# A change to a kernel

A Trainium2 kernel in Tile for eight cores. Each change is traced through the code before it is run; then its result is given, and at the end why.

## The inputs

From the reference program:

~~~python
D_MODEL = 1024
BATCH = 1
SEQ = 1024
DEPTH = 2
N_POOL_LAYERS = DEPTH // 2
N_ATTN_LAYERS = DEPTH - N_POOL_LAYERS
POOL_WINDOWS = (2, 4, 8, 16)
N_POOL_GROUPS = len(POOL_WINDOWS)
POOL_GROUP_WIDTH = D_MODEL // N_POOL_GROUPS
HEAD_DIM = 64
N_HEADS = D_MODEL // HEAD_DIM
Q_BLOCK = 128
ATTN_SCALE = HEAD_DIM ** -0.5
NEG_BIG = -1e30
N_GROUPS = 4
EXPERTS_PER_GROUP = 4
N_EXPERTS = N_GROUPS * EXPERTS_PER_GROUP
TOP_K = 2
D_EXPERT = D_MODEL // 4
EPS = 1e-6
kernel_name = "yoco_pool_fox_hmoe_trunk"
_drawn_inputs = setup_float32
def setup_float32(seed: int = 0) -> dict:
    key = jax.random.key(0)
    ks = jax.random.split(key, 21)
    f32 = jnp.float32
    D = D_MODEL
    HD_ALL = N_HEADS * HEAD_DIM
    GW = POOL_GROUP_WIDTH
    def nrm(k, shape, fan_in):
        return jax.random.normal(k, shape, f32) * fan_in ** -0.5
    def gain(k, shape):
        return 1.0 + 0.02 * jax.random.normal(k, shape, f32)
    return {
        "x": jax.random.normal(ks[0], (BATCH, SEQ, D), f32),
        "mix_norm": gain(ks[1], (DEPTH, D)),
        "ffn_norm": gain(ks[2], (DEPTH, D)),
        "pool_w": nrm(ks[3], (N_POOL_LAYERS, N_POOL_GROUPS, GW, GW), GW),
        "pool_scale": 0.5 + 0.05 * jax.random.normal(ks[4], (N_POOL_LAYERS, D), f32),
        "kv_norm": gain(ks[5], (D,)),
        "w_k": nrm(ks[6], (D, HD_ALL), D),
        "w_v": nrm(ks[7], (D, HD_ALL), D),
        "w_f": nrm(ks[8], (D, N_HEADS), D),
        "b_f": 2.0 + 0.5 * jax.random.normal(ks[9], (N_HEADS,), f32),
        "w_q": nrm(ks[10], (N_ATTN_LAYERS, D, HD_ALL), D),
        "w_o": nrm(ks[11], (N_ATTN_LAYERS, HD_ALL, D), HD_ALL),
        "router_g": nrm(ks[12], (DEPTH, D, N_GROUPS), D),
        "router_g_b": 0.01 * jax.random.normal(ks[13], (DEPTH, N_GROUPS), f32),
        "router_e": nrm(ks[14], (DEPTH, D, N_EXPERTS), D),
        "router_e_b": 0.01 * jax.random.normal(ks[15], (DEPTH, N_EXPERTS), f32),
        "w_gate": nrm(ks[16], (DEPTH, N_EXPERTS, D, D_EXPERT), D),
        "w_up": nrm(ks[17], (DEPTH, N_EXPERTS, D, D_EXPERT), D),
        "w_down": nrm(ks[18], (DEPTH, N_EXPERTS, D_EXPERT, D), D_EXPERT),
        "final_norm": gain(ks[19], (D,)),
    }
def setup_float32(seed=0):
    import zlib
    import numpy as np
    out = dict(_drawn_inputs(seed))
    spreads = {}
    factors = {'kv_norm': 3.462, 'router_g_b': 4.47, 'router_e_b': 3.584, 'final_norm': 2.836}
    for name, (base, spread) in spreads.items():
        noise = np.random.default_rng([zlib.crc32(name.encode()), seed]).standard_normal(out[name].shape)
        drawn = base * np.exp(spread * noise) if base else spread * noise
        out[name] = __import__('jax').numpy.asarray(drawn.astype(out[name].dtype))
    for name, factor in factors.items():
        out[name] = (out[name] * factor).astype(out[name].dtype)
    return out
def setup_inputs():
    return {k: jnp.asarray(v).astype(jnp.bfloat16) for k, v in setup_float32(0).items()}
~~~

## The kernel

This version passes the check below. Lines that stand in the diff are not repeated here, as marked.

~~~python
import numpy as np
import ml_dtypes
from concourse import mybir
import concourse.bass as bass
BF = mybir.dt.bfloat16
F32 = mybir.dt.float32
A = mybir.AluOpType
ACTF = mybir.ActivationFunctionType
AX = mybir.AxisListType
G = [list(range(8))]
EPS = 1e-6
# ... lines 12 to 23 stand in the diff
    tri_strict = (p[:, None] < p[None, :]).astype(np.float32)
    tri_incl = (p[:, None] <= p[None, :]).astype(np.float32)
    mask_qk = np.where(p[None, :] > p[:, None], NEG, 0.0)
# ... lines 27 to 34 stand in the diff
        for g, w in enumerate((2, 4, 8, 16)):
            for t in range(128):
                gt = c * 128 + t
                cnt = min(gt + 1, w)
                for s in range(gt - cnt + 1, gt + 1):
                    if s >= c * 128:
                        band[c, s - c * 128, g, t] += 1.0 / cnt
                    else:
                        bandh[c, s - (c * 128 - 16), g, t] += 1.0 / cnt
                band[c, t, g, t] -= 1.0
    return cb, cf, band.reshape(8 * 128, 512), bandh.reshape(8 * 16, 512)
def kernel(tc, ins, outs):
    nc = tc.nc
    bf = ml_dtypes.bfloat16
    cb_np, cf_np, band_np, bandh_np = _consts()
    cb_d = nc.inline_tensor(cb_np.astype(bf), name="cb_tab")
    cf_d = nc.inline_tensor(cf_np.astype(np.float32), name="cf_tab")
    band_d = nc.inline_tensor(band_np.astype(bf), name="band_tab")
    bandh_d = nc.inline_tensor(bandh_np.astype(bf), name="bandh_tab")
    pid = nc.sync.partition_id()
    with tc.sbuf_pool(name="cst", bufs=1) as cst, tc.sbuf_pool(name="wk", bufs=1) as wk, \
            tc.sbuf_pool(name="wp", bufs=2) as wp, \
            tc.psum_pool(name="psb", bufs=2) as psb, tc.psum_pool(name="psm", bufs=4) as psm:
        def sb(shape, dt, name, tag=None):
            return wk.tile(shape, dt, name=name, tag=tag or name)
        def mid(dt=F32, shape=None):
            return psm.tile(shape or ([128, 512] if dt == F32 else [128, 1024]), dt, name="mid", tag="mid")
        def big():
            return psb.tile([128, 1024], F32, name="big", tag="big")
        xs = sb([128, 1024], BF, "xs")
        xh = sb([16, 1024], BF, "xh")
        xrows = ins["x"].rearrange("b s d -> (b s) d")
        nc.sync.dma_start(out=xs[:], in_=xrows[bass.ds(pid * 128, 128), :])
        hst = nc.sync.snap(((pid + 7) % 8) * 128 + 112)
        nc.sync.dma_start(out=xh[:], in_=xrows[bass.ds(hst, 16), :])
        bnd = cst.tile([128, 4, 128], BF, name="bnd")
# ... lines 71 to 123 stand in the diff
        kin = sb([128, 8, 128], BF, "kin")
        qin = sb([128, 8, 128], BF, "qin")
        vin = sb([128, 8, 128], BF, "vin")
        lin = sb([128, 8, 2], F32, "lin")
        oin = sb([128, 8, 128], BF, "oin")
# ... lines 129 to 146 stand in the diff
        gps = mid(BF)
# ... lines 148 to 159 stand in the diff
        def a2a(o, i, pat="R p S f -> S p R f", repeat=False, sizes=None):
            s = cc.sems[nsem[0]]
            nsem[0] += 1
# ... lines 163 to 215 stand in the diff
            nc.vector.tensor_scalar(out=pen[:], in0=lg[:, 0:4], scalar1=gmax[:], scalar2=NEG, op0=A.is_lt, op1=A.mult)
            em = sb([128, 16], F32, "em")
            nc.vector.tensor_tensor(out=em[:].rearrange("p (a b) -> p a b", a=4), in0=lg[:, 4:20].rearrange("p (a b) -> p a b", a=4),
                                    in1=pen[:].unsqueeze(2).broadcast_to([128, 4, 4]), op=A.add)
            top = sb([128, 8], F32, "top")
            nc.vector.max(out=top[:], in_=em[:])
            sel = sb([128, 16], BF, "sel")
            nc.vector.tensor_scalar(out=sel[:], in0=em[:], scalar1=top[:, 1:2], scalar2=None, op0=A.is_ge)
            pps = mid()
            nc.tensor.matmul(pps[:, 0:16], lhsT=tri_s, rhs=sel[:], start=True, stop=True)
            posx = sb([128, 16], F32, "posx")
            nc.vector.scalar_tensor_tensor(out=posx[:], in0=pps[:, 0:16], scalar=1.0, in1=sel[:], op0=A.add, op1=A.mult)
            posr = posx[:].rearrange("p (r j) -> p r j", j=2)
            P = sb([128, 2, 2, 8, 16], BF, "P")
            for j in range(2):
                nc.vector.tensor_tensor(out=P[:, j], in0=iota, in1=posr[:, :, j].unsqueeze(1).unsqueeze(3).broadcast_to([128, 2, 8, 16]), op=A.is_equal)
            ngm = sb([128, 1], F32, "ngm")
            nc.gpsimd.tensor_scalar(out=ngm[:], in0=gmax[:], scalar1=-1.0, scalar2=None, op0=A.mult)
            gex = sb([128, 4], F32, "gex")
            gsum = sb([128, 1], F32, "gsum")
            nc.scalar.activation(gex[:], lg[:, 0:4], ACTF.Exp, bias=ngm[:], accum_out=gsum[:])
            nv0 = sb([128, 1], F32, "nv0")
            nc.gpsimd.tensor_scalar(out=nv0[:], in0=top[:, 0:1], scalar1=-1.0, scalar2=None, op0=A.mult)
            eex = sb([128, 16], F32, "eex")
            nc.scalar.activation(eex[:], em[:], ACTF.Exp, bias=nv0[:])
            gat = sb([128, 16], F32, "gat")
            esum = sb([128, 1], F32, "esum")
            nc.vector.tensor_tensor_reduce(out=gat[:], in0=eex[:], in1=sel[:], scale=1.0, scalar=0.0, op0=A.mult, op1=A.add, accum_out=esum[:])
            den = sb([128, 1], F32, "den")
            nc.vector.tensor_tensor(out=den[:], in0=esum[:], in1=gsum[:], op=A.mult)
            nc.vector.reciprocal(den[:], den[:])
            nc.vector.tensor_scalar(out=gat[:], in0=gat[:], scalar1=den[:], scalar2=None, op0=A.mult)
            for j in range(2):
                xsrc = sb([128, 8, 8, CAP], BF, f"xsrc{j}")
                for kp in range(4):
                    xp = mid()
                    for kk in range(2):
                        k = 2 * kp + kk
                        nc.tensor.matmul(xp[:, kk * 256:kk * 256 + 256], lhsT=hn[:, k * 128:(k + 1) * 128],
                                         rhs=P[:, j].rearrange("p a b c -> p (a b c)"), start=True, stop=True)
                    for kk in range(2):
                        k = 2 * kp + kk
                        src = xp[:, kk * 256:kk * 256 + 256].rearrange("p (s r q) -> p s r q", s=2, r=8)
                        dst = xsrc[:, :, k, :].rearrange("p r (s q) -> p s r q", s=2)
                        if kk == 0:
                            nc.scalar.activation(dst, src, ACTF.Copy, scale=gc[:, 2 + l, k:k + 1])
                        else:
                            nc.vector.tensor_scalar(out=dst, in0=src, scalar1=gc[:, 2 + l, k:k + 1], scalar2=None, op0=A.mult)
                a2a(xin[l][j][:].rearrange("p r k s -> p r (k s)"), xsrc[:].rearrange("p r k s -> p r (k s)"))
            gps2 = mid(BF)
            gr_ = gat[:].rearrange("p (r j) -> p r j", j=2)
            for j in range(2):
                Pg = sb([128, 2, 8, 16], BF, f"Pg{j}")
                nc.gpsimd.tensor_tensor(out=Pg[:], in0=P[:, j], in1=gr_[:, :, j].unsqueeze(1).unsqueeze(3).broadcast_to([128, 2, 8, 16]), op=A.mult)
                for s in range(2):
                    nc.tensor.transpose(gps2[:, (2 * j + s) * 128:(2 * j + s + 1) * 128], Pg[:, s].rearrange("p r q -> p (r q)"), ident)
            GT = sb([128, 4, 128], BF, "GT")
            nc.vector.tensor_copy(GT[:].rearrange("p a b -> p (a b)"), gps2[:, 0:512])
            for j in range(2):
                wg, wu, wd = experts[j]
                x_ = xin[l][j]
                hh = sb([128, 2, 2, 8, 16], BF, f"hh{j}")
                for f in range(2):
                    gp = mid()
                    up = mid()
                    for k in range(8):
                        nc.tensor.matmul(gp[:, 0:256], lhsT=wg[:, k, f * 128:(f + 1) * 128], rhs=x_[:, :, k, :], start=k == 0, stop=k == 7)
                    for k in range(8):
                        nc.tensor.matmul(up[:, 0:256], lhsT=wu[:, k, f * 128:(f + 1) * 128], rhs=x_[:, :, k, :], start=k == 0, stop=k == 7)
                    sil = wp.tile([128, 256], F32, name="sil", tag="sil")
                    nc.scalar.activation(sil[:], gp[:, 0:256], ACTF.Silu)
                    v4 = lambda t: t.rearrange("p (r s q) -> p r s q", r=8, s=2)
                    nc.vector.tensor_tensor(out=hh[:, f].rearrange("p s r q -> p r s q"), in0=v4(up[:, 0:256]), in1=v4(sil[:]), op=A.mult)
                ysrc = sb([128, 2, 1024], BF, "ysrc", f"xsrc{j}")
                for s in range(2):
                    yp = big()
                    for f in range(2):
                        lh = hh[:, f, s].rearrange("p r q -> p (r q)")
                        for n in range(2):
                            nc.tensor.matmul(yp[:, 512 * n:512 * n + 512], lhsT=lh, rhs=wd[:, f, 512 * n:512 * n + 512], start=f == 0, stop=f == 1)
                    nc.scalar.activation(ysrc[:, s, 0:512], yp[:, 0:512], ACTF.Copy)
                    nc.vector.tensor_copy(ysrc[:, s, 512:1024], yp[:, 512:1024])
                a2a(yin[l][j][:].rearrange("p s d -> p (s d)"), ysrc[:].rearrange("p s d -> p (s d)"), pat="R (S a) d -> S (R a) d", sizes={"a": 16})
            cp = big()
            for j in range(2):
                for s in range(2):
                    for n in range(2):
                        nc.tensor.matmul(cp[:, 512 * n:512 * n + 512], lhsT=GT[:, 2 * j + s], rhs=yin[l][j][:, s, 512 * n:512 * n + 512],
                                         start=(j == 0 and s == 0), stop=(j == 1 and s == 1))
# ... lines 305 to 313 stand in the diff
            nc.vector.tensor_tensor(out=dst[:], in0=tp[:].rearrange("p (a b) -> p a b", a=8),
                                    in1=gc[:, vec, :].unsqueeze(2).broadcast_to([128, 8, 128]), op=A.mult)
        fps = mid()
        nc.tensor.matmul(fps[:, 0:16], lhsT=onesb[0:1, :], rhs=fbias[:], start=True, stop=False)
        for k in range(8):
            nc.tensor.matmul(fps[:, 0:16], lhsT=hTk[:, k], rhs=wf[:, k], start=False, stop=k == 7)
        z = sb([128, 16], F32, "z")
        nc.vector.tensor_copy(z[:], fps[:, 0:16])
        za = sb([128, 16], F32, "za")
        nc.scalar.activation(za[:], z[:], ACTF.Abs)
        nc.scalar.activation(za[:], za[:], ACTF.Exp, scale=-1.0)
        nc.scalar.activation(za[:], za[:], ACTF.Ln, bias=1.0)
        lf = sb([128, 8, 2], F32, "lf")
        zr = z[:].rearrange("p (s e) -> p s e", e=2)
        zar = za[:].rearrange("p (s e) -> p s e", e=2)
        for e in range(2):
            nc.vector.scalar_tensor_tensor(out=lf[:, :, 1 - e], in0=zr[:, :, e], scalar=0.0, in1=zar[:, :, e], op0=A.min, op1=A.subtract)
        a2a(lin[:], lf[:])
        def projT(wt, src, dst, scale):
            for hf in range(2):
                pp = mid()
                for s in range(4):
                    for k in range(8):
                        nc.tensor.matmul(pp[:, s * 128:(s + 1) * 128], lhsT=wt[:, k, (4 * hf + s) * 128:(4 * hf + s + 1) * 128], rhs=src[:, k], start=k == 0, stop=k == 7)
                nc.scalar.activation(dst[:, 4 * hf:4 * hf + 4].rearrange("p a b -> p (a b)"), pp[:], ACTF.Copy, scale=scale)
        ksrc = sb([128, 8, 128], BF, "ksrc")
        projT(wkk, hTk, ksrc, 1.0)
        a2a(kin[:], ksrc[:])
        qsrc = sb([128, 8, 128], BF, "qsrc")
        projT(wqq, hTq, qsrc, 0.125)
        a2a(qin[:], qsrc[:])
        vsrc = sb([128, 8, 128], BF, "vsrc")
        vp = big()
        for n in range(2):
            for k in range(8):
                nc.tensor.matmul(vp[:, 512 * n:512 * n + 512], lhsT=hTk[:, k], rhs=wvv[:, k, 512 * n:512 * n + 512], start=k == 0, stop=k == 7)
# ... lines 350 to 359 stand in the diff
        nc.gpsimd.memset(fq[:], 0.0)
# ... lines 361 to 449 stand in the diff
        invf = rms_inv(h, "fin")
        fo = sb([128, 1024], BF, "fo", "hn")
        nc.vector.scalar_tensor_tensor(out=fo[:], in0=h[:], scalar=invf[:], in1=fgb[:], op0=A.mult, op1=A.mult)
        a2a(fin[:], fo[:], pat="R p f -> S p R f", repeat=True)
        cctx.__exit__(None, None, None)
        nc.sync.dma_start(out=outs[0][0].rearrange("(r p) d -> p r d", p=128), in_=fin[:])
~~~

## The check

Each version is built for the chip and then run in the instruction-level simulator with its race detector on. The run must end, and the outputs must be finite and agree with the reference within bounds. A version can fail by a data race, a semaphore race, a deadlock, NaN or inf, wrong values, a read of memory that it has not written, or a refusal by the build. The simulator fills memory that was never written with NaN and refuses most reads of bytes that still belong to an earlier tile. Tile gives a tile its slot at its first write; tiles of one tag take their slots in the order in which the code first writes them, while other ready work may be reordered; a deadlock over slots is found when the kernel is built.

## Change 1, to the kernel above

~~~diff
--- before.py
+++ after.py
@@ -12,12 +12,7 @@
 CAP = 32
 NEG = -1e30
 def input_shard_spec():
-    e = ("core_a", "core_b", "hbm")
-    return {
-        "w_gate": (None, e, None, None),
-        "w_up": (None, e, None, None),
-        "w_down": (None, e, None, None),
-    }
+    return {}
 def _consts():
     p = np.arange(128)
     ident = np.eye(128)
@@ -27,8 +22,11 @@
     mask_kq = np.where(p[:, None] > p[None, :], NEG, 0.0)
     iota = np.zeros((128, 2, 8, 16), np.float32)
     iota[:] = (np.arange(2)[:, None, None] * 16 + np.arange(16)[None, None, :]) + 1.0
-    cb = np.concatenate([ident, tri_strict, mask_qk, mask_kq, np.ones((128, 128))], axis=1)
-    cf = np.concatenate([tri_incl, np.ones((128, 128)), iota.reshape(128, 256)], axis=1)
+    blk = np.zeros((128, 2, 128))
+    blk[64:, 0] = 1.0
+    blk[:64, 1] = 1.0
+    cb = np.concatenate([ident, tri_strict, mask_qk, mask_kq, np.ones((128, 128)), blk.reshape(128, 256)], axis=1)
+    cf = np.concatenate([tri_incl, np.ones((128, 128)), iota.reshape(128, 256), ident], axis=1)
     band = np.zeros((8, 128, 4, 128), np.float32)
     bandh = np.zeros((8, 16, 4, 128), np.float32)
     for c in range(8):
@@ -71,53 +69,57 @@
         bndh = cst.tile([16, 4, 128], BF, name="bndh")
         nc.sync.dma_start(out=bnd[:], in_=band_d[bass.ds(pid * 128, 128), :].rearrange("p (g t) -> p g t", g=4))
         nc.sync.dma_start(out=bndh[:], in_=bandh_d[bass.ds(pid * 16, 16), :].rearrange("p (g t) -> p g t", g=4))
-        cb = cst.tile([128, 5, 128], BF, name="cb")
-        nc.scalar.dma_start(out=cb[:], in_=cb_d[:, :].rearrange("p (a b) -> p a b", a=5))
-        cf = cst.tile([128, 512], F32, name="cf")
-        nc.scalar.dma_start(out=cf[:], in_=cf_d[:, :])
-        ident, tri_s, mqk, mkq, onesb = (cb[:, i] for i in range(5))
-        tri_f, ones_f = cf[:, 0:128], cf[:, 128:256]
-        iota = cf[:, 256:512].rearrange("p (s r q) -> p s r q", s=2, r=8)
-        pw = cst.tile([128, 4, 2, 256], BF, name="pw")
-        nc.scalar.dma_start(out=pw[:], in_=ins["pool_w"][0].rearrange("g (k p) d -> p g k d", p=128))
-        psc = cst.tile([128, 1024], BF, name="psc")
-        nc.scalar.dma_start(out=psc[:], in_=ins["pool_scale"][0:1, :].broadcast_to([128, 1024]))
-        fgb = cst.tile([128, 1024], BF, name="fgb")
+        cb = cst.tile([128, 7, 128], BF, name="cb")
         gr = cst.tile([40, 128], BF, name="gr")
         nc.scalar.dma_start(out=gr[0:16, :], in_=ins["mix_norm"].rearrange("l (k p) -> (l k) p", p=128))
         nc.scalar.dma_start(out=gr[16:32, :], in_=ins["ffn_norm"].rearrange("l (k p) -> (l k) p", p=128))
         nc.scalar.dma_start(out=gr[32:40, :], in_=ins["kv_norm"].rearrange("(k p) -> k p", p=128))
+        nc.scalar.dma_start(out=cb[:], in_=cb_d[:, :].rearrange("p (a b) -> p a b", a=7))
+        ident, tri_s, mqk, mkq, onesb = (cb[:, i] for i in range(5))
+        pw = cst.tile([128, 4, 2, 256], BF, name="pw")
+        nc.sync.dma_start(out=pw[:], in_=ins["pool_w"][0].rearrange("g (k p) d -> p g k d", p=128))
+        psc = cst.tile([128, 1024], BF, name="psc", tag="psc")
+        nc.sync.dma_start(out=psc[:], in_=ins["pool_scale"][0:1, :].broadcast_to([128, 1024]))
+        cf = cst.tile([128, 640], F32, name="cf")
+        nc.sync.dma_start(out=cf[:], in_=cf_d[:, :])
+        tri_f, ones_f, ident_f = cf[:, 0:128], cf[:, 128:256], cf[:, 512:640]
+        iota = cf[:, 256:512].rearrange("p (s r q) -> p s r q", s=2, r=8)
         rw = cst.tile([128, 2, 8, 20], BF, name="rw")
-        rbias = cst.tile([1, 2, 20], BF, name="rbias")
-        for l in range(2):
-            nc.scalar.dma_start(out=rw[:, l, :, 0:4], in_=ins["router_g"][l].rearrange("(k p) e -> p k e", p=128))
-            nc.scalar.dma_start(out=rw[:, l, :, 4:20], in_=ins["router_e"][l].rearrange("(k p) e -> p k e", p=128))
-            nc.scalar.dma_start(out=rbias[:, l, 0:4], in_=ins["router_g_b"][l:l + 1, :])
-            nc.scalar.dma_start(out=rbias[:, l, 4:20], in_=ins["router_e_b"][l:l + 1, :])
-        wf = cst.tile([128, 8, 16], BF, name="wf")
-        nc.scalar.dma_start(out=wf[:], in_=ins["w_f"].rearrange("(k p) e -> p k e", p=128))
-        fbias = cst.tile([1, 16], BF, name="fbias")
-        nc.scalar.dma_start(out=fbias[:], in_=ins["b_f"].rearrange("(o e) -> o e", o=1))
+        rbias = cst.tile([128, 2, 20], BF, name="rbias")
+        def load_router(l):
+            nc.sync.dma_start(out=rw[:, l, :, 0:4], in_=ins["router_g"][l].rearrange("(k p) e -> p k e", p=128))
+            nc.sync.dma_start(out=rw[:, l, :, 4:20], in_=ins["router_e"][l].rearrange("(k p) e -> p k e", p=128))
+            nc.sync.dma_start(out=rbias[:, l, 0:4], in_=ins["router_g_b"][l:l + 1, :].broadcast_to([128, 4]))
+            nc.sync.dma_start(out=rbias[:, l, 4:20], in_=ins["router_e_b"][l:l + 1, :].broadcast_to([128, 16]))
+        load_router(0)
         def load_experts(l):
             t = {}
             for j in range(2):
                 g = wk.tile([128, 8, 256], BF, name="eg", tag=f"eg{j}")
                 u = wk.tile([128, 8, 256], BF, name="eu", tag=f"eu{j}")
                 d = wk.tile([128, 2, 1024], BF, name="ed", tag=f"ed{j}")
-                nc.sync.dma_start(out=g[:], in_=ins["w_gate"][l, j].rearrange("(k p) f -> p k f", p=128))
-                nc.sync.dma_start(out=u[:], in_=ins["w_up"][l, j].rearrange("(k p) f -> p k f", p=128))
-                nc.sync.dma_start(out=d[:], in_=ins["w_down"][l, j].rearrange("(k p) f -> p k f", p=128))
+                eid = bass.ds(eids[j], 1)
+                nc.sync.dma_start(out=g[:], in_=ins["w_gate"][l, eid].rearrange("e (k p) f -> p (e k) f", p=128))
+                nc.sync.dma_start(out=u[:], in_=ins["w_up"][l, eid].rearrange("e (k p) f -> p (e k) f", p=128))
+                nc.sync.dma_start(out=d[:], in_=ins["w_down"][l, eid].rearrange("e (k p) f -> p (e k) f", p=128))
                 t[j] = (g, u, d)
             return t
+        eids = [nc.sync.snap(pid * 2), nc.sync.snap(pid * 2 + 1)]
         def load_sq(ap, tag):
             t = wk.tile([128, 8, 1024], BF, name="sq", tag=tag)
             for c in range(4):
                 nc.sync.dma_start(out=t[:, 2 * c:2 * c + 2], in_=ap[256 * c:256 * c + 256].rearrange("(k p) f -> p k f", p=128))
             return t
         experts0 = load_experts(0)
+        wf = cst.tile([128, 8, 16], BF, name="wf")
+        nc.sync.dma_start(out=wf[:], in_=ins["w_f"].rearrange("(k p) e -> p k e", p=128))
+        fbias = cst.tile([1, 16], BF, name="fbias")
+        nc.sync.dma_start(out=fbias[:], in_=ins["b_f"].rearrange("(o e) -> o e", o=1))
         wkk = load_sq(ins["w_k"], "sqk")
         wqq = load_sq(ins["w_q"][0], "sqq")
         wvv = load_sq(ins["w_v"], "sqv")
+        load_router(1)
+        fgb = cst.tile([128, 1024], BF, name="fgb", tag="psc")
         nc.sync.dma_start(out=fgb[:], in_=ins["final_norm"].rearrange("(o e) -> o e", o=1).broadcast_to([128, 1024]))
         xin = [[sb([128, 8, 8, CAP], BF, f"xin{l}{j}") for j in range(2)] for l in range(2)]
         yin = [[sb([128, 2, 1024], BF, f"yin{l}{j}") for j in range(2)] for l in range(2)]
@@ -129,18 +131,20 @@
         fin = sb([128, 8, 1024], BF, "fin")
         shared = [t[:] for l in range(2) for t in xin[l] + yin[l]] + [kin[:], qin[:], vin[:], lin[:], oin[:], fin[:]]
         sumsq_junk = sb([128, 1024], BF, "junk")
-        eps_t = cst.tile([128, 1], F32, name="eps_t")
-        nc.vector.memset(eps_t[:], EPS)
+        wz = cst.tile([128, 512], BF, name="wz")
+        nc.vector.memset(wz[:], 0.0)
+        wps = mid()
+        for _ in range(14):
+            nc.tensor.matmul(wps[:], lhsT=wz[:, 0:128], rhs=wz[:], start=True, stop=True)
         mhalf = cst.tile([128, 1], F32, name="mhalf")
         nc.gpsimd.memset(mhalf[:], -0.5)
         def rms_inv(src, name, parts=128):
             ss = sb([parts, 2], F32, name + "ss")
-            nc.scalar.activation(sumsq_junk[0:parts, 0:512], src[:, 0:512], ACTF.Square, accum_out=ss[:, 0:1])
+            nc.scalar.activation(sumsq_junk[0:parts, 0:512], src[:, 0:512], ACTF.Square, scale=1.0 / 32, accum_out=ss[:, 0:1])
             nc.vector.tensor_tensor_reduce(out=sumsq_junk[0:parts, 512:1024], in0=src[:, 512:1024], in1=src[:, 512:1024],
-                                           scale=1.0, scalar=0.0, op0=A.mult, op1=A.add, accum_out=ss[:, 1:2])
+                                           scale=1.0 / 1024, scalar=0.0, op0=A.mult, op1=A.add, accum_out=ss[:, 1:2])
             ms = sb([parts, 1], F32, name + "ms")
-            nc.gpsimd.tensor_tensor(out=ms[:], in0=ss[:, 0:1], in1=ss[:, 1:2], op=A.add)
-            nc.gpsimd.tensor_scalar(out=ms[:], in0=ms[:], scalar1=1.0 / 1024, scalar2=EPS, op0=A.mult, op1=A.add)
+            nc.gpsimd.tensor_scalar(out=ms[:], in0=ss[:, 0:1], scalar1=ss[:, 1:2], scalar2=EPS, op0=A.add, op1=A.add)
             inv = sb([parts, 1], F32, name + "inv")
             nc.gpsimd.tensor_tensor(out=inv[:], in0=ms[:], in1=mhalf[0:parts], op=A.pow)
             return inv
@@ -148,12 +152,10 @@
         nc.tensor.transpose(gps[:, 0:40], gr[:], ident[0:40, 0:40])
         gc = cst.tile([128, 5, 8], F32, name="gc")
         nc.vector.tensor_copy(gc[:].rearrange("p a b -> p (a b)"), gps[:, 0:40])
-        rwg = cst.tile([128, 2, 8, 20], BF, name="rwg")
-        for l in range(2):
-            nc.gpsimd.tensor_tensor(out=rwg[:, l], in0=rw[:, l], in1=gc[:, 2 + l, :].unsqueeze(2).broadcast_to([128, 8, 20]), op=A.mult)
-        pw2 = pw
-        for k in range(2):
-            nc.gpsimd.tensor_tensor(out=pw2[:, :, k], in0=pw[:, :, k], in1=psc[:].rearrange("p (g d) -> p g d", g=4), op=A.mult)
+        rwg0 = cst.tile([128, 8, 20], F32, name="rwg0")
+        nc.gpsimd.tensor_tensor(out=rwg0[:], in0=rw[:, 0], in1=gc[:, 2, :].unsqueeze(2).broadcast_to([128, 8, 20]), op=A.mult)
+        rwg1 = cst.tile([128, 8, 20], BF, name="rwg1")
+        nc.gpsimd.tensor_tensor(out=rwg1[:], in0=rw[:, 1], in1=gc[:, 3, :].unsqueeze(2).broadcast_to([128, 8, 20]), op=A.mult)
         cctx = tc.collective(replica_groups=G, shared_outs=shared, sems=14)
         cc = cctx.__enter__()
         nsem = [0]
@@ -163,53 +165,74 @@
             kw = {"repeat": pat} if repeat else {"rearrange": pat}
             inc = cc.remote_dma_broadcast_einops(o, i, remote_sem=s, sizes=sizes, **kw)
             cc.wait_inc(s, inc, acquire=[o])
+        fl3 = lambda t: t[:].rearrange("p a b -> p (a b)")
         inv0 = rms_inv(xs, "n0")
         invh = rms_inv(xh, "n0h", 16)
-        nc.vector.tensor_scalar(out=bnd[:].rearrange("p a b -> p (a b)"), in0=bnd[:].rearrange("p a b -> p (a b)"), scalar1=inv0[:], scalar2=None, op0=A.mult)
-        nc.vector.tensor_scalar(out=bndh[:].rearrange("p a b -> p (a b)"), in0=bndh[:].rearrange("p a b -> p (a b)"), scalar1=invh[:], scalar2=None, op0=A.mult)
-        dT = sb([128, 8, 128], BF, "dT", "hT")
+        bhi = sb([128, 4, 128], BF, "bhi", "pT0")
+        blo = sb([128, 4, 128], BF, "blo", "pT1")
+        bhh = sb([16, 4, 128], BF, "bhh", "pT2")
+        nc.vector.tensor_scalar(out=fl3(bhi), in0=fl3(bnd), scalar1=inv0[:], scalar2=None, op0=A.mult)
+        nc.vector.scalar_tensor_tensor(out=fl3(blo), in0=fl3(bnd), scalar=inv0[:], in1=fl3(bhi), op0=A.mult, op1=A.subtract)
+        nc.gpsimd.tensor_scalar(out=fl3(bhh), in0=fl3(bndh), scalar1=invh[:], scalar2=None, op0=A.mult)
+        dTh = sb([128, 8, 128], BF, "dTh", "hT")
+        dTl = sb([128, 8, 128], BF, "dTl", "hTq")
         for half in range(2):
             dps = mid()
             for kk in range(4):
                 k = half * 4 + kk
                 o = dps[:, kk * 128:(kk + 1) * 128]
-                nc.tensor.matmul(o, lhsT=xs[:, k * 128:(k + 1) * 128], rhs=bnd[:, k // 2], start=True, stop=False)
-                nc.tensor.matmul(o, lhsT=xh[:, k * 128:(k + 1) * 128], rhs=bndh[:, k // 2], start=False, stop=True)
+                nc.tensor.matmul(o, lhsT=xs[:, k * 128:(k + 1) * 128], rhs=bhi[:, k // 2], start=True, stop=False)
+                nc.tensor.matmul(o, lhsT=xs[:, k * 128:(k + 1) * 128], rhs=blo[:, k // 2], start=False, stop=False)
+                nc.tensor.matmul(o, lhsT=xh[:, k * 128:(k + 1) * 128], rhs=bhh[:, k // 2], start=False, stop=True)
             for kk in range(4):
                 k = half * 4 + kk
                 o = dps[:, kk * 128:(kk + 1) * 128]
-                if k % 2:
-                    nc.scalar.activation(dT[:, k], o, ACTF.Copy, scale=gc[:, 0, k:k + 1])
-                else:
-                    nc.vector.tensor_scalar(out=dT[:, k], in0=o, scalar1=gc[:, 0, k:k + 1], scalar2=None, op0=A.mult)
+                nc.scalar.activation(dTh[:, k], o, ACTF.Copy, scale=gc[:, 0, k:k + 1])
+                nc.vector.scalar_tensor_tensor(out=dTl[:, k], in0=o, scalar=gc[:, 0, k:k + 1], in1=dTh[:, k], op0=A.mult, op1=A.subtract)
         yps = big()
-        for g in range(4):
-            for k in range(2):
-                nc.tensor.matmul(yps[:, g * 256:(g + 1) * 256], lhsT=dT[:, 2 * g + k], rhs=pw2[:, g, k], start=k == 0, stop=k == 1)
         h = sb([128, 1024], F32, "h")
         for s in range(2):
+            for g in (2 * s, 2 * s + 1):
+                for i, dT in enumerate((dTh, dTl)):
+                    for k in range(2):
+                        nc.tensor.matmul(yps[:, g * 256:(g + 1) * 256], lhsT=dT[:, 2 * g + k], rhs=pw[:, g, k], start=(i == 0 and k == 0), stop=(i == 1 and k == 1))
             sl = slice(512 * s, 512 * s + 512)
-            nc.vector.tensor_tensor(out=h[:, sl], in0=yps[:, sl], in1=xs[:, sl], op=A.add)
-        def normT(name):
+            nc.vector.tensor_tensor(out=h[:, sl], in0=yps[:, sl], in1=psc[:, sl], op=A.mult)
+            nc.vector.tensor_tensor(out=h[:, sl], in0=h[:, sl], in1=xs[:, sl], op=A.add)
+        def norm_hn(name):
             inv = rms_inv(h, name)
             hn = sb([128, 1024], BF, "hn")
             nc.scalar.activation(hn[:, 0:512], h[:, 0:512], ACTF.Copy, scale=inv[:])
             nc.vector.tensor_scalar(out=hn[:, 512:1024], in0=h[:, 512:1024], scalar1=inv[:], scalar2=None, op0=A.mult)
+            return inv, hn
+        def transposes(hn):
             tp = mid(BF)
             for k in range(8):
                 nc.tensor.transpose(tp[:, k * 128:(k + 1) * 128], hn[:, k * 128:(k + 1) * 128], ident)
-            return hn, tp
+            return tp
         def moe(l, experts):
-            hn, tp = normT(f"f{l}")
-            hT = sb([128, 8, 128], BF, "hT")
-            nc.scalar.activation(hT[:, 0:4].rearrange("p a b -> p (a b)"), tp[:, 0:512], ACTF.Copy)
-            nc.vector.tensor_copy(hT[:, 4:8].rearrange("p a b -> p (a b)"), tp[:, 512:1024])
+            lg = sb([128, 20], F32, "lg")
             lps = mid()
-            nc.tensor.matmul(lps[:, 0:20], lhsT=onesb[0:1, :], rhs=rbias[:, l], start=True, stop=False)
-            for k in range(8):
-                nc.tensor.matmul(lps[:, 0:20], lhsT=hT[:, k], rhs=rwg[:, l, k], start=False, stop=k == 7)
-            lg = sb([128, 20], F32, "lg")
-            nc.vector.tensor_copy(lg[:], lps[:, 0:20])
+            if l == 0:
+                tpf = big()
+                for k in range(8):
+                    nc.tensor.transpose(tpf[:, k * 128:(k + 1) * 128], h[:, k * 128:(k + 1) * 128], ident_f)
+                inv, hn = norm_hn("f0")
+                hT = sb([128, 8, 128], F32, "hT32", "xsrc0")
+                nc.scalar.activation(fl3(hT)[:, 0:512], tpf[:, 0:512], ACTF.Copy)
+                nc.vector.tensor_copy(fl3(hT)[:, 512:1024], tpf[:, 512:1024])
+                for k in range(8):
+                    nc.tensor.matmul(lps[:, 0:20], lhsT=hT[:, k], rhs=rwg0[:, k], start=k == 0, stop=k == 7)
+                nc.vector.scalar_tensor_tensor(out=lg[:], in0=lps[:, 0:20], scalar=inv[:], in1=rbias[:, l], op0=A.mult, op1=A.add)
+            else:
+                inv, hn = norm_hn("f1")
+                tp = transposes(hn)
+                hT = sb([128, 8, 128], BF, "hT")
+                nc.scalar.activation(fl3(hT)[:, 0:512], tp[:, 0:512], ACTF.Copy)
+                nc.vector.tensor_copy(fl3(hT)[:, 512:1024], tp[:, 512:1024])
+                for k in range(8):
+                    nc.tensor.matmul(lps[:, 0:20], lhsT=hT[:, k], rhs=rwg1[:, k], start=k == 0, stop=k == 7)
+                nc.vector.tensor_tensor(out=lg[:], in0=lps[:, 0:20], in1=rbias[:, l], op=A.add)
             gmax = sb([128, 1], F32, "gmax")
             nc.vector.tensor_reduce(out=gmax[:], in_=lg[:, 0:4], axis=AX.X, op=A.max)
             pen = sb([128, 4], F32, "pen")
@@ -305,9 +328,51 @@
             for n in range(2):
                 sl = slice(512 * n, 512 * n + 512)
                 nc.vector.tensor_tensor(out=h[:, sl], in0=cp[:, sl], in1=h[:, sl], op=A.add)
+            overflow(l, hn, sel, posx, gat)
+        def overflow(l, hn, sel, posx, gat):
+            nps = mid()
+            nc.tensor.matmul(nps[:, 0:16], lhsT=onesb, rhs=sel[:], start=True, stop=True)
+            cnt = sb([1, 16], mybir.dt.int32, "cnt")
+            nc.vector.tensor_copy(cnt[:], nps[0:1, 0:16])
+            cmx = sb([1, 1], mybir.dt.int32, "cmx")
+            nc.vector.tensor_reduce(out=cmx[:], in_=nps[0:1, 0:16], axis=AX.X, op=A.max)
+            over = nc.values_load(cmx[0:1, 0:1], min_val=0, max_val=128)
+            with tc.If(over > CAP):
+                go = sb([128, 16], F32, "go")
+                nc.vector.scalar_tensor_tensor(out=go[:], in0=posx[:], scalar=CAP + 0.5, in1=gat[:], op0=A.is_gt, op1=A.mult)
+                tp = transposes(hn)
+                hTg = sb([128, 8, 128], BF, "hTg", "hT")
+                nc.vector.tensor_tensor(out=hTg[:], in0=tp[:].rearrange("p (a b) -> p a b", a=8),
+                                        in1=gc[:, 2 + l, :].unsqueeze(2).broadcast_to([128, 8, 128]), op=A.mult)
+                for e in range(16):
+                    ce = nc.values_load(cnt[0:1, e:e + 1], min_val=0, max_val=128)
+                    with tc.If(ce > CAP):
+                        op = big()
+                        for f in range(2):
+                            g = sb([128, 8, 128], BF, "fbg", "pT0")
+                            u = sb([128, 8, 128], BF, "fbu", "pT1")
+                            d = sb([128, 1024], BF, "fbd", "pT2")
+                            fs = slice(128 * f, 128 * f + 128)
+                            nc.sync.dma_start(out=g[:], in_=ins["w_gate"][l, e, :, fs].rearrange("(k p) f -> p k f", p=128))
+                            nc.sync.dma_start(out=u[:], in_=ins["w_up"][l, e, :, fs].rearrange("(k p) f -> p k f", p=128))
+                            nc.sync.dma_start(out=d[:], in_=ins["w_down"][l, e, fs, :])
+                            gp = mid()
+                            for i, w in enumerate((g, u)):
+                                for k in range(8):
+                                    nc.tensor.matmul(gp[:, 128 * i:128 * i + 128], lhsT=w[:, k], rhs=hTg[:, k], start=k == 0, stop=k == 7)
+                            sil = wp.tile([128, 256], F32, name="sil", tag="sil")
+                            nc.scalar.activation(sil[:, 0:128], gp[:, 0:128], ACTF.Silu)
+                            ho = sb([128, 128], BF, "ho", "ho")
+                            nc.vector.tensor_tensor(out=ho[:], in0=gp[:, 128:256], in1=sil[:, 0:128], op=A.mult)
+                            for n in range(2):
+                                nc.tensor.matmul(op[:, 512 * n:512 * n + 512], lhsT=ho[:], rhs=d[:, 512 * n:512 * n + 512], start=f == 0, stop=f == 1)
+                        for n in range(2):
+                            sl = slice(512 * n, 512 * n + 512)
+                            nc.vector.scalar_tensor_tensor(out=h[:, sl], in0=op[:, sl], scalar=go[:, e:e + 1], in1=h[:, sl], op0=A.mult, op1=A.add)
         moe(0, experts0)
         experts1 = load_experts(1)
-        _, tp = normT("a1")
+        _, hn1 = norm_hn("a1")
+        tp = transposes(hn1)
         hTk = sb([128, 8, 128], BF, "hTk", "hT")
         hTq = sb([128, 8, 128], BF, "hTq")
         for dst, vec in ((hTk, 4), (hTq, 1)):
@@ -350,10 +415,11 @@
             nc.vector.tensor_copy(vsrc[:, 4 * n:4 * n + 4].rearrange("p a b -> p (a b)"), vp[:, 512 * n:512 * n + 512])
         a2a(vin[:], vsrc[:])
         woo = load_sq(ins["w_o"][0], "sqq")
-        KA = sb([128, 8, 128], BF, "KA")
-        KB = sb([128, 8, 128], BF, "KB")
-        QA = sb([128, 8, 128], BF, "QA")
-        QB = sb([128, 8, 128], BF, "QB")
+        flat = fl3
+        Kt = [sb([128, 8, 128], BF, f"Kt{e}") for e in range(2)]
+        Qt = [sb([128, 8, 128], BF, f"Qt{e}") for e in range(2)]
+        hd = [slice(64, 128), slice(0, 64)]
+        ag = [slice(0, 64), slice(64, 128)]
         fk = sb([128, 8, 128], BF, "fk")
         fq = sb([128, 8, 128], BF, "fq")
         nc.gpsimd.memset(fk[:], 0.0)
@@ -361,89 +427,141 @@
         for b0 in (0, 64):
             nc.gpsimd.memset(fk[:, :, b0 + 3:b0 + 5], 1.0)
             nc.gpsimd.memset(fq[:, :, b0:b0 + 3], 1.0)
-        qa0 = big()
-        for b in range(8):
-            nc.tensor.matmul(qa0[:, b * 128:(b + 1) * 128], lhsT=fq[:, b], rhs=ident, start=True, stop=True)
-        flat = lambda t: t[:].rearrange("p a b -> p (a b)")
-        nc.vector.tensor_copy(flat(QB)[0:64], qa0[0:64])
-        nc.scalar.activation(flat(QA)[64:128], qa0[64:128], ACTF.Copy)
-        nc.vector.tensor_copy(KA[0:64], kin[0:64])
-        nc.gpsimd.tensor_copy(KB[64:128], kin[64:128])
-        nc.vector.tensor_copy(QA[0:64], qin[0:64])
-        nc.gpsimd.tensor_copy(QB[64:128], qin[64:128])
-        va = sb([128, 8, 192], BF, "va")
-        nc.gpsimd.memset(va[:, :, 64:128], 1.0)
-        nc.vector.tensor_copy(va[:, :, 0:64], vin[:, :, 0:64])
-        nc.gpsimd.tensor_copy(va[:, :, 128:192], vin[:, :, 64:128])
+        va = sb([128, 8, 2, 66], BF, "va")
+        nc.gpsimd.memset(va[:, :, :, 64:66], 1.0)
         Fp = mid()
         nc.tensor.matmul(Fp[:, 0:16], lhsT=tri_f, rhs=lin[:].rearrange("p a b -> p (a b)"), start=True, stop=False)
         for r in range(7):
             for r2 in range(r + 1, 8):
                 nc.tensor.matmul(Fp[:, 2 * r2:2 * r2 + 2], lhsT=ones_f, rhs=lin[:, r], start=False, stop=(r == 6))
+        Fv = Fp[:, 0:16].rearrange("p (r e) -> p r e", e=2)
         Fr = sb([128, 8, 2], F32, "Fr")
-        Fv = Fp[:, 0:16].rearrange("p (r e) -> p r e", e=2)
-        nc.vector.tensor_scalar(out=Fr[:], in0=Fv, scalar1=-1.0, scalar2=None, op0=A.mult)
+        Fn = sb([128, 8, 2], F32, "Fn")
+        nc.vector.tensor_scalar(out=Fn[:], in0=Fv, scalar1=-1.0, scalar2=None, op0=A.mult)
+        prev = Fn
         for i in range(3):
-            hi = sb([128, 8, 2], BF, f"fhi{i}")
-            nc.vector.tensor_copy(hi[:], Fr[:])
-            for e in range(2):
-                nc.vector.tensor_copy(fk[:, :, 64 * e + i:64 * e + i + 1], hi[:, :, e:e + 1])
+            dst = fk[:].rearrange("p r (e c) -> p r e c", e=2)[:, :, :, i]
+            nc.vector.tensor_copy(dst, prev[:])
             if i < 2:
-                nc.vector.tensor_tensor(out=Fr[:], in0=Fr[:], in1=hi[:], op=A.subtract)
-        ka0 = big()
+                nc.vector.tensor_tensor(out=Fr[:], in0=prev[:], in1=dst, op=A.subtract)
+                prev = Fr
+        def aug_rows(src, dsts):
+            ps = big()
+            for b in range(8):
+                nc.tensor.matmul(ps[:, b * 128:(b + 1) * 128], lhsT=src[:, b], rhs=ident, start=True, stop=True)
+            nc.vector.tensor_copy(flat(dsts[0])[ag[0]], ps[ag[0]])
+            nc.scalar.activation(flat(dsts[1])[ag[1]], ps[ag[1]], ACTF.Copy)
+        def set_shift(val):
+            v = fq[:].rearrange("p r (e c) -> p r e c", e=2)
+            nc.vector.tensor_copy(v[:, :, :, 3], val)
+            nc.vector.tensor_tensor(out=v[:, :, :, 4], in0=val, in1=v[:, :, :, 3], op=A.subtract)
+            aug_rows(fq, Qt)
+        aug_rows(fk, Kt)
+        sqj = sb([128, 8, 128], BF, "sqj", "junk")
+        nc.scalar.activation(flat(sqj), flat(kin), ACTF.Square)
+        km = sb([128, 2], F32, "km")
+        for e in range(2):
+            kp = big()
+            for n in range(2):
+                nc.tensor.matmul(kp[:, 512 * n:512 * n + 512], lhsT=cb[:, 5 + e], rhs=flat(sqj)[:, 512 * n:512 * n + 512], start=True, stop=True)
+            nc.vector.tensor_reduce(out=km[:, e:e + 1], in_=kp[:], axis=AX.X, op=A.max)
+        for e in range(2):
+            nc.gpsimd.tensor_copy(Kt[e][hd[e]], kin[hd[e]])
+            nc.gpsimd.tensor_copy(Qt[e][hd[e]], qin[hd[e]])
+        sq2 = sb([128, 8, 128], BF, "sq2", "pT0")
+        nc.scalar.activation(flat(sq2), flat(qin), ACTF.Square)
+        qk = sb([128, 8, 128], BF, "qk", "pT1")
+        nc.vector.tensor_tensor(out=flat(qk), in0=flat(qin), in1=flat(kin), op=A.mult)
+        qp = mid()
+        e01 = cb[:, 5:7, 0]
         for b in range(8):
-            nc.tensor.matmul(ka0[:, b * 128:(b + 1) * 128], lhsT=fk[:, b], rhs=ident, start=True, stop=True)
-        nc.vector.tensor_copy(flat(KB)[0:64], ka0[0:64])
-        nc.scalar.activation(flat(KA)[64:128], ka0[64:128], ACTF.Copy)
-        osrc = sb([128, 8, 128], BF, "osrc", "ksrc")
-        for c in (1, 0):
-            mneg = sb([128, 4, 2], F32, f"mneg{c}")
-            for bi in range(4):
-                b = 4 * c + bi
-                for e, (Q, K) in enumerate(((QB, KB), (QA, KA))):
+            nc.tensor.matmul(qp[:, 2 * b:2 * b + 2], lhsT=sq2[:, b], rhs=e01, start=True, stop=True)
+            nc.tensor.matmul(qp[:, 16 + 2 * b:18 + 2 * b], lhsT=qk[:, b], rhs=e01, start=True, stop=True)
+        bnd2 = sb([128, 8, 2], F32, "bnd2")
+        nc.vector.scalar_tensor_tensor(out=bnd2[:], in0=qp[:, 0:16].rearrange("p (r e) -> p r e", e=2), scalar=1.03,
+                                       in1=km[:].unsqueeze(1).broadcast_to([128, 8, 2]), op0=A.mult, op1=A.mult)
+        half = cst.tile([128, 16], F32, name="half")
+        nc.gpsimd.memset(half[:], 0.5)
+        bm = sb([128, 8, 2], F32, "bm")
+        nc.gpsimd.tensor_tensor(out=bm[:].rearrange("p a b -> p (a b)"), in0=bnd2[:].rearrange("p a b -> p (a b)"), in1=half[:], op=A.pow)
+        sh = sb([128, 8, 2], F32, "sh")
+        nc.vector.scalar_tensor_tensor(out=sh[:], in0=Fn[:], scalar=-1.0, in1=bm[:], op0=A.mult, op1=A.subtract)
+        bad = sb([128, 8, 2], F32, "bad")
+        nc.vector.tensor_tensor(out=bad[:], in0=bm[:], in1=qp[:, 16:32].rearrange("p (r e) -> p r e", e=2), op=A.subtract)
+        badb = sb([128, 16], BF, "badb")
+        nc.vector.tensor_scalar(out=badb[:], in0=bad[:].rearrange("p a b -> p (a b)"), scalar1=70.0, scalar2=None, op0=A.is_gt)
+        bps = mid()
+        nc.tensor.matmul(bps[:, 0:16], lhsT=onesb, rhs=badb[:], start=True, stop=True)
+        bflag = sb([1, 1], mybir.dt.int32, "bflag")
+        nc.vector.tensor_reduce(out=bflag[:], in_=bps[0:1, 0:16], axis=AX.X, op=A.max)
+        set_shift(sh[:])
+        nc.gpsimd.tensor_copy(va[:, :, 0, 0:64], vin[:, :, 64:128])
+        nc.gpsimd.tensor_copy(va[:, :, 1, 0:64], vin[:, :, 0:64])
+        unsafe = nc.values_load(bflag[0:1, 0:1], min_val=0, max_val=128)
+        with tc.If(unsafe > 0):
+            zero = sb([128, 8, 2], F32, "zero")
+            nc.vector.memset(zero[:], 0.0)
+            set_shift(zero[:])
+            mneg = sb([128, 8, 2], F32, "mneg")
+            for b in range(8):
+                for e in range(2):
                     sp = big()
                     nk = (b + 1) * 128
                     for n0 in range(0, nk, 512):
                         n1 = min(nk, n0 + 512)
                         last = n1 == nk
-                        nc.tensor.matmul(sp[:, n0:n1], lhsT=Q[:, b], rhs=flat(K)[:, n0:n1], start=True, stop=not last)
+                        nc.tensor.matmul(sp[:, n0:n1], lhsT=Qt[e][:, b], rhs=flat(Kt[e])[:, n0:n1], start=True, stop=not last)
                         if last:
                             nc.tensor.matmul(sp[:, nk - 128:nk], lhsT=ident, rhs=mqk, start=False, stop=True)
-                    nc.vector.tensor_reduce(out=mneg[:, bi, e:e + 1], in_=sp[:, 0:nk], axis=AX.X, op=A.max, negate=True)
-            hi = sb([128, 4, 2], BF, f"mhi{c}")
-            nc.vector.tensor_copy(hi[:], mneg[:])
-            nc.vector.tensor_tensor(out=mneg[:], in0=mneg[:], in1=hi[:], op=A.subtract)
+                    nc.vector.tensor_reduce(out=mneg[:, b, e:e + 1], in_=sp[:, 0:nk], axis=AX.X, op=A.max, negate=True)
+            set_shift(mneg[:])
+        osrc = sb([128, 8, 128], BF, "osrc", "ksrc")
+        npt = [0]
+        for c in (1, 0):
             for e in range(2):
-                nc.vector.tensor_copy(fq[:, 4 * c:4 * c + 4, 64 * e + 3:64 * e + 4], hi[:, :, e:e + 1])
-                nc.vector.tensor_copy(fq[:, 4 * c:4 * c + 4, 64 * e + 4:64 * e + 5], mneg[:, :, e:e + 1])
-            qa = mid()
-            for bi in range(4):
-                nc.tensor.matmul(qa[:, bi * 128:(bi + 1) * 128], lhsT=fq[:, 4 * c + bi], rhs=ident, start=True, stop=True)
-            nc.vector.tensor_copy(flat(QB)[0:64, 512 * c:512 * c + 512], qa[0:64])
-            nc.scalar.activation(flat(QA)[64:128, 512 * c:512 * c + 512], qa[64:128], ACTF.Copy)
-            for e, (Q, K) in enumerate(((QB, KB), (QA, KA))):
+                K, Q = Kt[e], Qt[e]
                 op = mid()
-                nj = 4 * c + 4
-                for j in range(nj):
-                    q0 = max(0, (j - 4 * c) * 128)
-                    sp = mid()
-                    diag = j >= 4 * c
-                    nc.tensor.matmul(sp[:, q0:512], lhsT=K[:, j], rhs=flat(Q)[:, 512 * c + q0:512 * c + 512], start=True, stop=not diag)
-                    if diag:
-                        nc.tensor.matmul(sp[:, q0:q0 + 128], lhsT=ident, rhs=mkq, start=False, stop=True)
-                    pT = wp.tile([128, 512], BF, name="pT", tag="pT", bufs=4)
-                    nc.scalar.activation(pT[:, q0:512], sp[:, q0:512], ACTF.Exp)
-                    lh = va[:, j, 64:192] if e == 0 else va[:, j, 0:128]
-                    nc.tensor.matmul(op[:, q0:512], lhsT=lh, rhs=pT[:, q0:512], start=j == 0, stop=j == nj - 1)
-                rec = wp.tile([128, 512], F32, name="rec", tag="rec")
-                so, oo = (slice(0, 64), slice(64, 128)) if e == 0 else (slice(64, 128), slice(0, 64))
-                nc.vector.reciprocal(rec[oo], op[so])
-                nc.vector.tensor_tensor(out=flat(osrc)[oo, 512 * c:512 * c + 512], in0=op[oo], in1=rec[oo], op=A.mult)
+                opv = op[:, 0:264].rearrange("p (q d) -> p q d", q=4)
+                first = True
+                for j0 in range(0, 4 * c + 4, 2):
+                    sp = big()
+                    pT = sb([128, 1024], BF, "pT", f"pT{npt[0] % 4}")
+                    npt[0] += 1
+                    lay = []
+                    for j in (j0, j0 + 1):
+                        q0 = max(0, j - 4 * c)
+                        w = 512 - 128 * q0
+                        if j == j0:
+                            base = 0
+                        else:
+                            base = lay[0][3] if lay[0][3] + w <= 512 else 512
+                        lay.append((j, q0, base, w))
+                        o = sp[:, base:base + w]
+                        diag = j >= 4 * c
+                        nc.tensor.matmul(o, lhsT=K[:, j], rhs=flat(Q)[:, 512 * c + 128 * q0:512 * c + 512], start=True, stop=not diag)
+                        if diag:
+                            nc.tensor.matmul(sp[:, base:base + 128], lhsT=ident, rhs=mkq, start=False, stop=True)
+                    tot = lay[1][2] + lay[1][3]
+                    nc.scalar.activation(pT[:, 0:tot], sp[:, 0:tot], ACTF.Exp)
+                    for j, q0, base, w in lay:
+                        for q in range(q0, 4):
+                            nc.tensor.matmul(opv[:, q, 0:65], lhsT=pT[:, base + 128 * (q - q0):base + 128 * (q - q0) + 128], rhs=va[:, j, e, 0:65],
+                                             start=first, stop=(j == 4 * c + q), skip_group_check=True)
+                            first = False
+                rec = sb([128, 4], F32, f"rec{c}{e}")
+                nc.vector.reciprocal(rec[:], opv[:, :, 64])
+                nc.vector.tensor_tensor(out=osrc[:, 4 * c:4 * c + 4, hd[e]], in0=opv[:, :, 0:64], in1=rec[:].unsqueeze(2).broadcast_to([128, 4, 64]), op=A.mult)
         a2a(oin[:], osrc[:])
+        otp = mid(BF)
+        for k in range(8):
+            nc.tensor.transpose(otp[:, k * 128:(k + 1) * 128], oin[:, k], ident)
+        oT = sb([128, 8, 128], BF, "oT", "hT")
+        nc.scalar.activation(fl3(oT)[:, 0:512], otp[:, 0:512], ACTF.Copy)
+        nc.vector.tensor_copy(fl3(oT)[:, 512:1024], otp[:, 512:1024])
         wop = big()
         for n in range(2):
             for k in range(8):
-                nc.tensor.matmul(wop[:, 512 * n:512 * n + 512], lhsT=oin[:, k], rhs=woo[:, k, 512 * n:512 * n + 512], start=k == 0, stop=k == 7)
+                nc.tensor.matmul(wop[:, 512 * n:512 * n + 512], lhsT=oT[:, k], rhs=woo[:, k, 512 * n:512 * n + 512], start=k == 0, stop=k == 7)
             sl = slice(512 * n, 512 * n + 512)
             nc.vector.tensor_tensor(out=h[:, sl], in0=wop[:, sl], in1=h[:, sl], op=A.add)
         moe(1, experts1)
~~~

### Trace

1. The hunks in order.
- Spec: `input_shard_spec` returns `{}`.
- `_consts`: `cb` grows to 7 blocks, `cf` to 640 columns.
- Loads: moved between the scalar and sync queues. `fgb` takes tag `psc`, `rbias` becomes [128,2,20], experts are picked by `eids`.
- `wz`/`wps` warm-up added. `rms_inv` rescaled. `rwg` split into `rwg0` (F32) and `rwg1`.
- Pool layer: `bhi`/`blo`/`bhh` in tags pT0 to pT2, `dTh`/`dTl` in hT/hTq.
- `moe`: F32 router for l=0, with hT32 in tag xsrc0. New `overflow` with `tc.If`.
- Attention: Kt/Qt, `aug_rows`, `sqj` in tag "junk", `sq2`/`qk` in pT0/pT1, `tc.If(unsafe > 0)`, token-major output, `oT` in tag hT.

2. Experts. With no shard, `w_gate[l, eid]` is [1,1024,256]. The pattern `e (k p) f -> p (e k) f` gives [128,8,256], the shape of `g`. Core 0 takes experts 0 and 1, core 7 takes 14 and 15. This agrees with `posr`, which splits 16 columns as `(r j)`. The order of the old sharded axis is not printed, but the new indices stand alone.

3. Constants. Five blocks plus 256 columns make 7×128, matching `a=7`. For `cf`, 128+128+256+128 = 640, and `ident_f` is 512:640. `cb[:, 5]` is one for partitions 64 to 127 and pairs with `hd[0] = slice(64, 128)`. The head order matches `lf[:, :, 1 - e]`, which puts the head of partitions 64 to 127 at index 0.

4. Semaphores. Each `moe` makes 2+2 exchanges, so 8 in all; lin, kin, qin, vin, oin and fin add 6. That is 14, equal to `sems=14`.

5. PSUM slots. `big` takes 2 slots of 2 banks and `mid` 4 of one bank, so 8 banks. `wps` is one mid written 14 times and never read; nothing holds it afterwards. In attention `op` holds one mid while `sp` alternates two bigs, and each `sp` is freed by its Exp. No ring forms there.

6. Packed accumulation. `first` is true once per `op`, and later groups use `start=False`. The Trainium skill's PSUM page says the first flag clears the bits of the whole bank over the written quadrants, so the later columns overwrite on first touch and then add. The four groups use disjoint columns, 66 apart and 65 wide, ending at 263 of 264. For c=1, the last pair j=6,7 has widths 256 and 128, with bases 0 and 256, total 384. For j=4,5 the widths are 512 and 384, with bases 0 and 512, total 896. No matmul crosses a bank.

7. Space. The growth sites roughly offset: `va` shrinks 960 bytes, `fgb` joins `psc` and saves 2048, and the old pT and rec rings (8192) become pT0 to pT3 (8192). Against that stand 512 for `cb`, 512 for `cf`, 1024 for `wz`, 320 for the routers, 256 for `ho` and some hundreds in small tiles. An itemised sum comes to about 210,300 bytes against about 208 KiB, so it fits if small tiles pad to 32 bytes.

8. Shared tag `psc`. Does `fgb`, first written in code before the last reader of `psc`, lock up? `fgb` needs `psc` released, which needs `in1=psc[:, sl]` in the multiply into `h`. That multiply needs xs, xh, bnd, bndh, gr, cb, pw and psc, whose loads are all written ahead of the `fgb` DMA. The first reader of `fgb` is the final `fo`. Even if SP stalled at `fgb`, the multiply would still run. The edge points one way, with no cycle.

9. Tags hT and hTq. The hT sequence is dTh, the layer-0 hTg inside the If, hTk, oT, the layer-1 hT, hTg. `hTk` is last read by `vp`, whose data reach `oT` only through the exchange; no earlier tile is touched after its successor. `dTl` is read before `hTq` is written. For xsrc0: hT32, xsrc0, ysrc, each finished before the next.

10. Tags pT0 to pT3. bhi, blo and bhh end with the dps matmuls. fbg, fbu and fbd live inside `tc.If(ce > CAP)`. `sq2` and `qk` end with the `qp` matmuls, which feed `sh` before Q is filled. The first `pT` comes after. These queue up cleanly.

11. Tag "junk". The kept line `sumsq_junk = sb([128, 1024], BF, "junk")` has tag "junk", since `tag or name` falls to the name; pool `wk` has `bufs=1`, so one slot. The new line is `sqj = sb([128, 8, 128], BF, "sqj", "junk")`. When is `sumsq_junk` last used? It is a single tile, made once and closed over by `rms_inv`. Its writers are
`nc.scalar.activation(sumsq_junk[0:parts, 0:512], ...)` and the `tensor_tensor_reduce` into `sumsq_junk[0:parts, 512:1024]`, at each call: n0, n0h, f0, a1, then f1 in `moe(1, experts1)`, then `rms_inv(h, "fin")`. The last two stand in the code after `sqj`.

12. The consequence of step 11. A slot is freed only after every access to the tile that holds it. `sqj` takes the slot at its first write, `nc.scalar.activation(flat(sqj), flat(kin), ACTF.Square)`. So that write must wait for the f1 and fin accesses.

What do those wait for? The f1 call reads `h`. `h` is updated by `in0=wop[:, sl], in1=h[:, sl]`. `wop` reads `oT`, from `oin`, sent from `osrc`. `osrc` comes from `pT`, and `pT` from scores using `Qt`. The shift rows of `Qt` come from `set_shift(sh[:])`; `sh` uses `bm`, `bnd2`, `km`, and `km` is the maximum of `kp`, a matmul with `rhs=flat(sqj)`.

The chain closes: the `sqj` write waits for the release of `sumsq_junk`, that release waits for f1, f1 waits for `h` after attention, and attention waits for `sqj`. There is one slot, so reordering other ready work cannot break it.

13. Contrast with step 8. There the late reader of the old tile did not depend on the new tile; here it does, through data. The before version has no second tile under "junk", so the cycle is new.

14. Remaining places. `nc.values_load` of `cmx` and `bflag` reads int32 tiles written on VectorE. `Fn` is written before `prev`, and `Fr` before its re-use. `blo` reads one PSUM-free pair; `dTl` has one PSUM input and one SBUF input. GpSimd takes only SBUF operands: `Qt`, `Kt`, `va`, `bm`, `go` sources. `bps` and `nps` are read by VectorE. The columns of `va` at 64 to 65 are set to 1.0 and 0 to 63 are filled from `vin`. Nothing here fails ahead of scheduling.

15. Weighing. The only fault found is the slot cycle on tag "junk". It holds on every schedule, and it is met while the kernel is being built, before any value is computed. The forecast is a deadlock over the slot of "junk", found at build, with `sqj` unable to take the slot of `sumsq_junk`.

Verdict before the run: it deadlocks (chance of passing: 4 in 100).

### Result

The version deadlocked.

~~~text
concourse.bass_interp.DeadlockException: Deadlock detected!
Tile sqj_2097 (needed by I-2098, InstActivation from kernel.py::461) is waiting for a slot of tag 'junk' of pool 'wk' (bufs=1); all of that tag's slots are held by junk_188.
If the tiles on a line above must be live at the same time, raise bufs= for their tag or give some of them another tag.
Core 0, ins I-2101, InstMatmult from kernel.py::466 deadlocked waiting for instruction I-2098, InstActivation from kernel.py::461 to complete in instruction I-2101
Core 0, ins I-2102, InstMatmult from kernel.py::466 deadlocked waiting for instruction I-2098, InstActivation from kernel.py::461 to complete in instruction I-2102
Core 0, ins I-2102, InstMatmult from kernel.py::466 deadlocked waiting for instruction I-2101, InstMatmult from kernel.py::466 to start in instruction I-2102
Core 0, ins I-2103, InstTensorReduce from kernel.py::467 deadlocked waiting for instruction I-2102, InstMatmult from kernel.py::466 to complete in instruction I-2103
Core 0, ins I-2103, InstTensorReduce from kernel.py::467 deadlocked waiting for instruction I-2101, InstMatmult from kernel.py::466 to complete in instruction I-2103
Core 0, ins I-2105, InstMatmult from kernel.py::466 deadlocked waiting for instruction I-2101, InstMatmult from kernel.py::466 to start in instruction I-2105
Core 0, ins I-2106, InstMatmult from kernel.py::466 deadlocked waiting for instruction I
~~~

## Trying a fix

Steps 11 and 12 found this fault: sqj_2097, needed by I-2098 at line 461, waits for the single 'junk' slot of 'wk' that junk_188 holds. One repair is another slot; pT3 fits, since its other tiles are probability tiles first written after the kp matmuls.

~~~diff
--- before.py
+++ after.py
@@ -458,5 +458,5 @@
             aug_rows(fq, Qt)
         aug_rows(fk, Kt)
-        sqj = sb([128, 8, 128], BF, "sqj", "junk")
+        sqj = sb([128, 8, 128], BF, "sqj", "pT3")
         nc.scalar.activation(flat(sqj), flat(kin), ACTF.Square)
         km = sb([128, 2], F32, "km")
~~~

sumsq_junk becomes the only tile of its tag again. sqj ends with the kp matmuls, which precede km, sh and Qt, so the first pT of pT3 waits on nothing later. Both tiles take 2048 bytes a partition, so the space total stays. The risk left is a fault hidden until now: a race or a value beyond its bound. Chance of passing: 80 in 100.

The patched version passed the check.

The run confirms that the tag `pT3` cures the fault and that no further fault in the check lay behind it; the patched version was not run on a chip. The patch adds no order beyond the data's: each later `pT` already needs `Qt`, whose shift rows follow from `km` and so from the readers of `sqj`. No part of the change is given up. The printed lines show no other place to mend.

## Why change 1 failed

With one slot per tag, a new tile waits until the tile that holds the slot has had its last access, including accesses that the code writes later. The rule comes from the message and the check's account of slots. Before the change the tag `junk` had no second tile, so the `rms_inv` calls after attention could keep using the one tile that they close over.

On a chip. The build stops while the instructions are being ordered, so no program exists and nothing reaches a chip.

The trace in hindsight. The cause was reached as well as the outcome. Steps 11 and 12 decided it, by listing the `rms_inv` calls after `sqj` and following `h` back to `sqj`.

Two details are loose or false. Step 10: "end with the `qp` matmuls, which feed `sh`" holds for `sq2` only; the `qk` matmuls fill `qp[:, 16:32]`, which feeds `bad` and `bflag`. Its conclusion stands. Step 14 lists the `go` sources among GpSimd operands, but `go` is written by `nc.vector.scalar_tensor_tensor`; its sources `posx` and `gat` are SBUF tiles, so nothing fails there.

Recounted and right: 14 semaphores, 8 banks, totals 384 and 896, the 960 and 8192 bytes. The 210,300 bytes in step 7 were given without their full items, so the figure itself is not proven; the pass shows that the tiles fit.

No second fault was named, and none showed. The patched version shows that the spaces, tags and packed accumulation weighed in steps 6 to 10 build and pass the simulator.

To carry over. When a change gives a new tile the tag of an existing single-slot tile, list every access to the older tile, closures included. If the older tile is first written ahead of the new one and any of them can run only after the new tile's first write, whether through its data or through another order, the slot can never be freed.
